# A change to a kernel

A Trainium2 kernel in raw Bass. Each change is traced through the code before it is run; then its result is given, and at the end why.

## The inputs

From the reference program:

~~~python
D_MODEL = 1024
BATCH = 1
SEQ = 512
DEPTH = 1
RET_HEADS = 8
RET_DK = 64
RET_DV = 128
RET_CHUNK = 128
DIFF_HEADS = 8
DIFF_DK = 64
DIFF_DV = 2 * DIFF_DK
Q_BLOCK = 128
EPS = 1e-6
RET_QK = RET_HEADS * RET_DK
RET_V = RET_HEADS * RET_DV
DIFF_QK = DIFF_HEADS * 2 * DIFF_DK
DIFF_V = DIFF_HEADS * DIFF_DV
IN_SPLITS = (RET_QK, RET_QK, RET_V, RET_V, DIFF_QK, DIFF_QK, DIFF_V, DIFF_V, D_MODEL, D_MODEL)
N_IN = 2 * RET_QK + 2 * RET_V + 2 * DIFF_QK + 2 * DIFF_V + 2 * D_MODEL
D_MIX = D_MODEL
A_HEAD_DIM = 64
A_HEADS = (D_MIX // 2) // A_HEAD_DIM
A_WIDTH = A_HEADS * A_HEAD_DIM
DILATED_PATTERNS = ((128, 1), (512, 4), (2048, 16))
BLOCK = 128
B_HEADS = 8
QK_NOPE_DIM = 64
QK_ROPE_DIM = 32
V_HEAD_DIM = (D_MIX - A_WIDTH) // B_HEADS
B_WIDTH = B_HEADS * V_HEAD_DIM
Q_LORA_RANK = 256
KV_LORA_RANK = 128
ROPE_THETA = 10000.0
REL_BUCKETS = 32
REL_MAX_DISTANCE = 2048
IN_COLS = sum(IN_SPLITS_2)
_drawn_inputs = setup_inputs
def setup_inputs(seed=0):
    out = dict(first_inputs(seed))
    for name, value in second_inputs(seed + 1).items():
        if name != "x":
            out[name + "_2"] = value
    return out
def setup_inputs(seed=0):
    import zlib
    import numpy as np
    out = dict(_drawn_inputs(seed))
    spreads = {}
    factors = {'norm_g': 3.206,
     'ret_norm_g': 8.0,
     'diff_q_norm_g': 8.0,
     'diff_k_norm_g': 8.0,
     'diff_lq1': 200.0,
     'diff_lk1': 53.648,
     'diff_lq2': 8.0,
     'diff_lk2': 8.0,
     'diff_sub_norm_g': 8.0,
     'rel_bias_2': 8.0,
     'norm_gain_2': 6.105,
     'a_q_gain_2': 8.0,
     'a_k_gain_2': 8.0,
     'q_c_gain_2': 8.0,
     'kv_c_gain_2': 8.0,
     'qn_gain_2': 8.0,
     'qr_gain_2': 8.0,
     'kn_gain_2': 8.0,
     'kr_gain_2': 8.0}
    for name, (base, spread) in spreads.items():
        noise = np.random.default_rng([zlib.crc32(name.encode()), seed]).standard_normal(out[name].shape)
        drawn = base * np.exp(spread * noise) if base else spread * noise
        out[name] = __import__('jax').numpy.asarray(drawn.astype(out[name].dtype))
    for name, factor in factors.items():
        out[name] = (out[name] * factor).astype(out[name].dtype)
    return out
~~~

## The kernel

This version passes the check below. Parts that the changes do not touch are left out, as marked.

~~~python
from contextlib import ExitStack
import numpy as np
import concourse.bass as bass
from concourse import mybir
F32 = mybir.dt.float32
F32R = mybir.dt.float32r
I32 = mybir.dt.int32
ALU = mybir.AluOpType
ACT = mybir.ActivationFunctionType
AX = mybir.AxisListType
P = 128
S = 512
D = 1024
TT = S // P
KD = D // P
EPS = 1e-6
MASKED = -1.0e30
RH, RDK, RDV = 8, 64, 128
H, DK, DV = 8, 64, 128
# ... lines 20 to 24 left out
MLA_K = NOPE + ROPE
# ... lines 26 to 28 left out
TOP = 3.0e38
Z_CQ, Z_KCAT, Z_QLAT = 1536, 1536, 2304
# ... lines 31 to 53 left out
GROUPS = plan()
NG = len(GROUPS)
NK = [g[3] for g in GROUPS]
SLAB0 = [sum(NK[:i]) for i in range(NG)]
# ... lines 58 to 61 left out
BY_ACT = [g[4] in ("copy", "copykv", "tanh") for g in GROUPS]
G_RET_OUT, G_DIFF_OUT, G_OUT, G_LAYER2, G_UQ, G_UKV, G_OUT2 = 8, 20, 22, 24, 27, 30, 34
G_ROW, G_LAM, G_RET0, G_RET, G_LAT, G_CT, G_VALUES, G_GATES = 1, 2, 3, 4, 24, 26, 29, 32
G_QD, G_DIFF, G_DIFF0, G_DIFF1 = 10, 13, 13, 19
HEAD_NORM = {10: 0, 11: 1024, 14: 512, 15: 1536, 25: 0, 26: 512}
# ... lines 67 to 80 left out
        return 36 + 22 * (v - DIFF_SECOND + 1) // (DIFF_THIRD - DIFF_SECOND)
    return min(86, 58 + 28 * (v - DIFF_THIRD + 1) // (DIFF_LAST - DIFF_THIRD))
# ... lines 83 to 89 stand in the diff
    if v < HEADS_FIRST:
        return 0
    if v < HEADS_SECOND:
        return 9 * (v - HEADS_FIRST + 1) // (HEADS_SECOND - HEADS_FIRST)
# ... lines 94 to 99 stand in the diff
    return in_diff(g) or in_heads(g)
def turn_at(n):
    p, c = divmod(n + 5, 4)
    if not 1 <= p < H:
        return None
    if p < H // 2:
        return (p, c - 2) if c >= 2 else None
# ... lines 107 to 116 stand in the diff
    return in_diff(g) and g - 1 in HEAD_NORM and g - 1 > G_DIFF
NORMED_INPUT = [g[0] in ("w_in", "w_in_2") for g in GROUPS]
def shape_constants():
# ... lines 120 to 135 left out
    count = sum(((dd % r == 0) & (dd // r <= w // r)).astype(int) for w, r in ((128, 1), (512, 4), (2048, 16)))
# ... lines 137 to 148 left out
def build(nc, a):
    with ExitStack() as ctx:
        def sb(name, shape, dt, scope=ctx):
            return scope.enter_context(nc.sbuf_tensor(name, shape, dt))
        def sem(name):
            return ctx.enter_context(nc.semaphore(name))
# ... lines 155 to 166 left out
        with ExitStack() as scope:
            z_sb = sb("z_sb", [P, TT, 3072], F32, scope)
# ... lines 169 to 180 left out
        gateT = o_sb[:, :, :].rearrange("p t d -> p (t d)").rearrange("p (k s) -> p k s", k=KD)
        qT = sb("qT", [P, 4, S], F32)
        kT = sb("kT", [P, 4, S], F32)
        with ExitStack() as scope:
            cT_hi = sb("cT_hi", [P, 3, S], F32R, scope)
            cT_lo = sb("cT_lo", [P, 3, S], F32R, scope)
            rms_row = sb("rms_row", [P, S], F32, scope)
# ... lines 188 to 190 left out
        pT = sb("pT", [P, 2, 2, S], F32)
        bias = sb("bias", [P, 3, S], F32)
        dist = sb("dist", [P, S], F32)
        tmp = sb("tmp", [P, 2, 512], F32)
# ... lines 195 to 207 left out
        nmax = sb("nmax", [P, 2, 32], F32)
# ... lines 209 to 215 left out
        squares_2 = [gateT[:, i, :] for i in (0, 1, 4, 5)]
# ... lines 217 to 219 left out
        probs = sgd_sb[:, :, :].rearrange("p t d -> p (t d)").rearrange("p (n j s) -> p n j s", n=4, j=2)
# ... lines 221 to 224 left out
        Z = [ctx.enter_context(nc.psum_tensor(f"Z{i}", [P, 512], F32)) for i in range(4)]
        A = [ctx.enter_context(nc.psum_tensor(f"A{i}", [P, 512], F32)) for i in range(4)]
        kdec_c, qdec_c, chunk_c, freq_c = small[:, 0:8], small[:, 8:16], small[:, 16:20], small[:, 20:36]
        rms_ready, rms_mm, rms_in_row = sem("rms_ready"), sem("rms_mm"), sem("rms_in_row")
        pair_out, pair_gated, pair_hi, pair_lo = sem("pair_out"), sem("pair_gated"), sem("pair_hi"), sem("pair_lo")
        h_turned, h_qk, h_mm, h_max, h_exp = sem("h_turned"), sem("h_qk"), sem("h_mm"), sem("h_max"), sem("h_exp")
        h_inv, h_scaled, h_pt, h_pt_out, h_o = sem("h_inv"), sem("h_scaled"), sem("h_pt"), sem("h_pt_out"), sem("h_o")
# ... lines 232 to 240 left out
        hi_ready, lo_ready, slab_used, z_ready = sem("hi_ready"), sem("lo_ready"), sem("slab_used"), sem("z_ready")
        z_by_act, z_by_dve, th_ready, th_used = sem("z_by_act"), sem("z_by_dve"), sem("th_ready"), sem("th_used")
# ... lines 243 to 252 left out
        s_mm, s_max, s_exp, s_comb = sem("s_mm"), sem("s_max"), sem("s_exp"), sem("s_comb")
# ... lines 254 to 259 left out
        act_evacs = [sum(4 for g in range(n) if BY_ACT[g]) for n in range(NG + 1)]
# ... lines 261 to 266 left out
        def slab_freed(eng, s):
            g = GROUP_OF[s]
            if s == SLAB0[g] + NK[g] - 1:
                eng.wait_ge(z_ready, 4 * (g + 1))
# ... lines 271 to 277 left out
        def diff_probs(j, n, w):
            return x_sb[:, n % 4, 512 * j:512 * j + w]
# ... lines 280 to 296 left out
        def head_source(p, c):
            if p < H // 2:
                return z_sb[:, :, 512 * c + P * p:512 * c + P * (p + 1)]
            c0 = (Z_KCAT if c % 2 else Z_QLAT) + MLA_K * (2 * (p - H // 2) + c // 2)
            return z_sb[:, :, c0:c0 + MLA_K]
        def head_rows(p, j):
            return slice(DK * j, DK * (j + 1)) if p < H // 2 else slice(0, MLA_K)
        def head_slot(p, j):
            return 2 * (p % 2) + (j if p >= H // 2 else 0)
        def head_values(p, j, kb):
            if p < H // 2:
# ... lines 308 to 313 stand in the diff
            if p < 3:
                return gateT[:, 4 + p, :]
            return z_sb[:, p - 3, 0:512] if p < 7 else z_sb[:, 0, 512:1024]
# ... lines 317 to 320 left out
        def _(sp):
# ... lines 322 to 354 left out
            sp.dma_start(lam_v[:, :, :], a["lam_vectors"].to_broadcast([P, 4, DK])).then_inc(d_loaded, 16)
            sp.dma_start(pos_i[:, :], a["positions"]).then_inc(d_loaded, 16)
            for c in range(5, len(CHUNKS)):
# ... lines 358 to 365 left out
                    for t in range(TT):
                        sp.dma_start(x_sb[:, t, :], a["x"][0, P * t:P * (t + 1), :]).then_inc(x_again, 16)
# ... lines 368 to 374 stand in the diff
                            sp.wait_ge(rms_ready, 2)
                        else:
                            sp.wait_ge(h_max, 8 * (p - 1))
                        for j in range(2):
                            v = bias_dram[2 * p + j, 0:S]
                            shifted = bass.AP(tensor=v.tensor, offset=640 * (2 * p + j), ap=[[1, P], [1, S]])
                            slot = 2 * (p % 2) + j
                            sp.dma_start(head_bias(slot), shifted).then_inc(dil_in[slot], 16)
                chunk(c)
            for i in range(2):
                for t in range(TT):
                    sp.wait_ge(z_by_dve, dve_evacs[NG - 2 + i] + t + 1)
# ... lines 387 to 390 left out
        def _(act):
            count = {"t": 0, "th": 0, "acc": 0}
# ... lines 393 to 403 left out
            def take(g, t):
                _, _, width, _, kind, arg = GROUPS[g]
                if kind != "gateT":
                    act.wait_ge(z_ready, 4 * g + t + 1)
                if kind == "copy":
                    if g == G_RET_OUT + 2 and t == 0:
                        act.wait_ge(z_by_dve, dve_evacs[G_RET_OUT + 2])
                    if g == 0:
                        act.copy(z_ret[:, t, 0:512], Z[t][:, :]).then_inc(z_by_act, 1)
                    elif NORMED_INPUT[g]:
                        layer = int(g >= G_LAYER2)
                        act.wait_ge(rms_ready, layer + 1)
                        act.activation((z_ret if g < G_RET else z_sb)[:, t, arg:arg + width], Z[t][:, 0:width], ACT.Copy,
                                       scale=rms[:, layer, 0, t:t + 1]).then_inc(z_by_act, 1)
                    else:
                        act.copy(z_sb[:, t, arg:arg + width], Z[t][:, 0:width]).then_inc(z_by_act, 1)
                elif kind == "copykv":
                    act.copy(m_sb[:, t, arg:arg + width], Z[t][:, 0:width]).then_inc(z_by_act, 1)
                elif kind == "tanh":
                    act.activation(tanh_of(g)[:, t, arg:arg + width], Z[t][:, :], ACT.Tanh,
                                   scale=rms[:, 0, 1, t:t + 1]).then_inc(z_by_act, 1)
                elif kind == "gate_d":
                    if t >= 2:
                        act.wait_ge(z_by_dve, dve_evacs[g] + t - 1)
                    elif g == G_DIFF:
                        act.wait_ge(th_used, 8)
                    else:
                        act.wait_ge(z_by_dve, dve_evacs[G_DIFF] + t + 3)
                    act.activation(tmp[:, t % 2, :], Z[t][:, :], ACT.Tanh,
                                   scale=rms[:, 0, 1, t:t + 1]).then_inc(gd_tanh, 1)
                elif kind in ("gate", "gateT"):
                    if kind == "gateT":
                        if count["th"] > 2 * TT:
                            act.wait_ge(th_used, count["th"] - 1)
                        act.wait_ge(z_by_dve, dve_evacs[g] + t + 1)
                        act.activation(tmp[:, t % 2, :], gateT[:, arg // P + t, :], ACT.Tanh,
                                       scale=0.5).then_inc(th_ready, 1)
                    else:
                        if count["th"] >= TT:
                            act.wait_ge(th_used, count["th"] - TT + 1)
                        act.activation(gate_th[:, t, :], Z[t][:, :], ACT.Tanh,
                                       scale=rms[:, 0, 1, t:t + 1]).then_inc(th_ready, 1)
                    count["th"] += 1
# ... lines 447 to 470 left out
            def latent_square(q):
                what, i = LATENT_SQUARES[q]
                if what == "k":
                    act.wait_ge(z_by_act, act_evacs[G_UKV + 2])
                elif q == 0:
                    act.wait_ge(z_by_act, act_evacs[G_UQ + 2])
                if q >= 2:
                    act.wait_ge(lat_summed, q - 1)
                if what == "k":
                    src = m_sb[:, i, :].rearrange("p (h e) -> p h e", h=H)[:, :, 0:NOPE]
                    dst = tmp[:, q % 2, :].rearrange("p (h e) -> p h e", h=H)
                else:
                    t, half = divmod(i, 2)
                    src = z_sb[:, t, Z_QLAT + 384 * half:Z_QLAT + 384 * (half + 1)]
                    dst = tmp[:, q % 2, 0:384]
                act.activation(dst, src, ACT.Square).then_inc(lat_square, 1)
            def retention(stage):
                def turned_q(p):
                    act.wait_ge(r_t, turn_job("q", p) + 1)
                    for hh in range(2):
                        rows = slice(RDK * hh, RDK * (hh + 1))
# ... lines 492 to 505 left out
                for p in range(1, pairs + 1) if stage == KD else ():
                    if p + 1 < pairs:
                        turned_k(p + 1)
                    for hh in range(2):
                        h = 2 * (p - 1) + hh
                        act.wait_ge(r_i, 2 * p)
                        act.copy(o_sb[:, :, RDV * h:RDV * (h + 1)],
                                 Z[hh][:, :].rearrange("p (t e) -> p t e", t=TT)).then_inc(r_xe, 1)
# ... lines 514 to 523 left out
            def diff():
                N = 4 * H
                for n in range(N + 4):
                    h, i = divmod(n, 4)
                    if n < N:
                        for j in range(2):
                            act.wait_ge(s_max, 2 * n + j + 1)
# ... lines 531 to 537 left out
                    if i == 2 and n >= 6:
                        hd = (n - 6) // 4
                        act.wait_ge(o_mm, 4 * hd + 4)
                        for t in range(TT):
                            c = 32 + H * t + hd
                            act.activation(prob[:, 1, 0, P * t:P * (t + 1)], A[3][:, DV * t:DV * (t + 1)], ACT.Square,
                                           accum_out=stat[:, c:c + 1]).then_inc(o_squared, 1)
                    yield
            def heads_turned(p, c):
                K, slot = (P, head_slot(p, 0)) if p < H // 2 else (MLA_K, head_slot(p, c // 2))
                gain = cols[0:K, 37 + c:38 + c] if p < H // 2 else cols[0:K, 39 + c % 2:40 + c % 2]
                bank = A[3] if turn_number(p, c) == 1 else A[2]
                act.wait_ge(h_turned, turn_number(p, c) + 1)
                act.activation((kT if c % 2 else qT)[0:K, slot, :], bank[0:K, :], ACT.Copy, scale=gain).then_inc(h_qk, 1)
# ... lines 552 to 558 stand in the diff
                        p = SPLIT_STEP[n]
                        act.wait_ge(pair_gated, p + 1)
                        act.wait_ge(z_ready, 4 * G_GATES if p < 3 else 4 * G_OUT2)
                        act.copy(pair_split(p)[0], o_raw(p)).then_inc(pair_hi, 1)
                def exps(n, j):
                    w = P * (n % 4 + 1)
                    act.wait_ge(h_max, 2 * n + j + 1)
                    act.activation(probs[:, n % 4, j, 0:w], probs[:, n % 4, j, 0:w], ACT.Exp, bias=nmax[:, j, n:n + 1],
# ... lines 567 to 580 left out
                split(N + 3)
                yield
# ... lines 583 to 600 stand in the diff
                hi(s + 3)
                if g == G_DIFF0 and k == 1:
# ... lines 603 to 606 left out
                for t in range(TT):
                    for _ in range(diff_due(v + t) - diff_due(v + t - 1)):
                        next(steps)
# ... lines 610 to 622 left out
            steps, head_steps = diff(), heads()
# ... lines 624 to 675 left out
        def _(pool):
# ... lines 677 to 681 left out
            count = {"sq": 0}
# ... lines 683 to 689 left out
            def square(src, width, bufs=squares_1):
                q, n = count["sq"], len(bufs)
                if q >= n:
                    pool.wait_ge(sq_used, q - n + 1)
                dst = bufs[q % n][:, 0:width]
                if len(src.shape) == 3:
                    dst = dst.rearrange("p (t e) -> p t e", t=src.shape[1])
                pool.tensor_tensor(dst, src, src, ALU.mult).then_inc(sq_ready, 1)
                count["sq"] += 1
            def retention(stage):
# ... lines 700 to 708 left out
                if stage == 0:
                    pool.wait_ge(c_loaded, 32)
                    pool.wait_ge(z_by_act, 16)
# ... lines 712 to 714 left out
                for p in range(1, RH // 2 + 1) if stage == KD else ():
                    if p + 1 < RH // 2:
                        decayed_keys(p + 1)
                    for hh in range(2):
# ... lines 719 to 724 stand in the diff
                    pool.wait_ge(sq_used, RH + TT * len(HEAD_NORM))
                rope = q4[:, :, :, NOPE:MLA_K]
                half = ROPE // 2
                t1, t2 = rope[:, :, :, 0:half], rope[:, :, :, half:ROPE]
                a1, a2 = (gateT[:, i, :].rearrange("p (t h f) -> p t h f", t=TT, h=H) for i in range(2))
# ... lines 730 to 746 left out
            def diff_bias(h):
                if h >= 2:
                    pool.wait_ge(s_max, 8 * (h - 1))
# ... lines 750 to 753 left out
            def diff():
                N = 4 * H
# ... lines 756 to 768 left out
            def heads():
                N = 4 * H
# ... lines 771 to 783 left out
                def low(n):
                    if n in SPLIT_STEP:
# ... lines 786 to 788 left out
                        pool.tensor_tensor(lo_, o_raw(p), hi_, ALU.subtract).then_inc(pair_lo, 1)
# ... lines 790 to 802 left out
            def heads_slot(g, k, steps):
                v = heads_slot_of(g, k)
                lo(SLAB0[g] + k + 3)
                for t in range(TT):
                    for _ in range(heads_due(v + t) - heads_due(v + t - 1)):
                        next(steps)
                    if v + t in ROTATIONS:
                        latent_queries(ROTATIONS[v + t])
            def diff_slot(g, k, steps):
# ... lines 812 to 815 left out
                for half in range(2):
                    if normed_in(g) and k < 2:
                        c0, t = HEAD_NORM[g - 1], 2 * k + half
                        pool.wait_ge(z_by_act, act_evacs[g - 1] + t + 1)
                        square(z_sb[:, t, c0:c0 + 512], 512, squares_d)
                    for _ in range(diff_due(v + 2 * half + 1) - diff_due(v + 2 * half - 1)):
                        next(steps)
            steps, head_steps = diff(), heads()
            for g in range(NG + 1):
# ... lines 825 to 834 stand in the diff
                    retention(KD)
                if in_diff(g):
                    for k in range(KD):
                        diff_slot(g, k, steps)
                    continue
                if in_heads(g):
                    for k in range(NK[g]):
                        heads_slot(g, k, head_steps)
                    continue
                for k in range(3, n):
# ... lines 845 to 847 left out
                    if g and g - 1 in HEAD_NORM and k < 7:
                        c0, t = HEAD_NORM[g - 1], k - 3
                        pool.wait_ge(z_by_act, act_evacs[g - 1] + t + 1)
                        square(z_sb[:, t, c0:c0 + 512], 512, squares_2 if g >= G_LAYER2 else squares_1)
        @block.vector
        def _(dve):
# ... lines 854 to 858 left out
            count = {"t": 0, "sq": 0, "th": 0}
# ... lines 860 to 936 left out
            def take(g, t):
                _, _, width, _, kind, arg = GROUPS[g]
                if BY_ACT[g]:
                    return
                zt = Z[t][:, :]
                if kind == "gate_d":
                    dve.wait_ge(gd_tanh, arg // 512 * TT + t + 1)
                    if g == G_DIFF and t == 0:
                        dve.wait_ge(t_lo, TURN0[G_RET_OUT] + KD)
                    dve.scalar_tensor_tensor(o_sb[:, t, arg:arg + 512], tmp[:, t % 2, :], 1.0, zt, ALU.add,
                                             ALU.mult).then_inc(z_by_dve, 1)
                    return
                if kind == "gate":
                    count["th"] += 1
                    dve.wait_ge(th_ready, count["th"])
                    th = gate_th[:, t, :]
                    dve.scalar_tensor_tensor(th, th, 1.0, zt, ALU.add, ALU.mult).then_inc(z_by_dve, 1)
                    if t == TT - 1:
                        dve.wait_ge(o_normed, 4)
                        for u in range(TT):
                            dve.wait_ge(z_by_dve, dve_evacs[g] + u + 1)
                            o = o_sb[:, u, arg:arg + 512]
                            dve.scalar_tensor_tensor(o, o, rms[:, 0, 0, u:u + 1], gate_th[:, u, :], ALU.mult,
                                                     ALU.mult).then_inc(th_used, 1)
                    return
                dve.wait_ge(z_ready, 4 * g + t + 1)
                if kind == "mix":
                    dve.scalar_tensor_tensor(m_sb[:, t, arg:arg + 512], sg_sb[:, t, arg:arg + 512], 1.0, zt,
                                             ALU.add, ALU.mult).then_inc(z_by_dve, 1)
                elif kind == "mixadd":
                    dve.scalar_tensor_tensor(gate_th[:, t, :], tanh_of(g)[:, t, arg:arg + 512], 1.0, zt,
                                             ALU.add, ALU.mult).then_inc(z_by_dve, 1)
                    if t == TT - 1:
                        for u in range(TT):
                            dve.wait_ge(z_by_dve, dve_evacs[g] + u + 1)
                            m = m_sb[:, u, arg:arg + 512]
                            dve.tensor_tensor(m, m, gate_th[:, u, :], ALU.add).then_inc(gated, 1)
                elif kind == "residual":
                    if g == G_OUT and t == 0:
# ... lines 976 to 998 stand in the diff
                dve.wait_ge(o_out, n)
                sums = stat[:, 32:64].rearrange("p (t h) -> p t h", t=TT)[:, :, n - H // 2:n]
                link(dve.tensor_scalar(rs_a[:, 0:16].rearrange("p (t h) -> p t h", t=TT), sums, 1.0 / DV, EPS,
                                       ALU.mult, ALU.add))
# ... lines 1003 to 1014 left out
            def scale_heads():
                dve.wait_ge(sq_used, count["sq"])
# ... lines 1017 to 1022 left out
            def retention():
                def states(p):
# ... lines 1025 to 1027 left out
                    for c in range(3):
                        src = (A[3], A[3], A[2])[c]
                        for hh in range(2):
                            rows = slice(RDK * hh, RDK * (hh + 1))
                            add = src[rows, 256 * (c % 2) + P * hh:256 * (c % 2) + P * (hh + 1)]
# ... lines 1033 to 1048 left out
                for p in range(pairs + 1):
# ... lines 1050 to 1062 left out
                    if p:
                        for hh in range(2):
# ... lines 1065 to 1068 left out
                            dve.scalar_tensor_tensor(o, Z[2 + hh][:, P:S].rearrange("p (t e) -> p t e", t=3),
                                                     qdec_c[:, h:h + 1], o, ALU.mult, ALU.add).then_inc(r_o, 1)
# ... lines 1071 to 1074 left out
            def diff():
                N = 4 * H
                for n in range(N + 4):
                    h, i = divmod(n, 4)
                    if 1 <= n < N + 1:
                        dve.wait_ge(s_exp, 2 * n)
                        dve.reciprocal(rinv[:, n - 1, 0:2], rsum[:, n - 1, 0:2]).then_inc(s_inv, 1)
                    if n < N:
                        w = P * (i + 1)
                        if i == 0:
                            dve.wait_ge(bias_r, h + 1)
# ... lines 1086 to 1094 stand in the diff
                        dve.wait_ge(p_t, m + 1)
                        if m >= 2:
                            dve.wait_ge(o_mm, m - 1)
                        dve.tensor_copy(pT[:, 0, m % 2, 0:wm], A[2][:, 0:wm]).then_inc(p_out, 1)
                    if i == 3 and n >= 7:
                        hd = h - 1
                        dve.wait_ge(o_squared, TT * (hd + 1))
                        if hd % (H // 2) == 0:
                            dve.wait_ge(z_by_dve, dve_evacs[(G_DIFF0 + 4 if hd else G_DIFF0) + 1])
# ... lines 1104 to 1106 left out
                    if 1 <= n < N + 1:
# ... lines 1108 to 1111 left out
                        dve.scalar_tensor_tensor(p0, p0, rinv[:, m, 0:1], diff_probs(1, m, wm), ALU.mult,
                                                 ALU.add).then_inc(s_comb, 1)
# ... lines 1114 to 1135 left out
            def heads():
                N = 4 * H
                def scores(n, j):
                    p, i = divmod(n, 4)
                    w = P * (i + 1)
                    slot = 2 * (p % 2) + j
                    if i == 0 and p < H // 2:
                        dve.wait_ge(dil_in[slot], 16 * (p // 2 + 1))
                    if n == 4 * (H // 2) and j == 0:
                        dve.wait_ge(causal_in, 16)
# ... lines 1146 to 1160 stand in the diff
                    if 0 <= n - 2 < N:
                        turned_probs(n - 2, 0)
                    if 1 <= n < N + 1:
# ... lines 1164 to 1167 left out
                    if 0 <= n - 2 < N:
                        turned_probs(n - 2, 1)
                    if n + 1 < N:
                        scores(n + 1, 0)
# ... lines 1172 to 1182 stand in the diff
                    for _ in range(heads_due(v + t) - heads_due(v + t - 1)):
                        next(steps)
# ... lines 1185 to 1194 stand in the diff
                n = TT * heads * half
                a1, a2 = (scr[:, i, 0:n].rearrange("p (t h f) -> p t h f", t=TT, h=heads) for i in range(2))
# ... lines 1197 to 1205 left out
            def latent_start():
# ... lines 1207 to 1216 left out
                dve.tensor_scalar(angles[:, 64:128], angles[:, 64:128], 1.5707963267948966, None,
                                  ALU.add).then_inc(trig_in, 1)
# ... lines 1219 to 1240 left out
            def latent_sums(q):
                what, i = LATENT_SQUARES[q]
                dve.wait_ge(lat_square, q + 1)
                if what == "k":
                    view = tmp[:, q % 2, :].rearrange("p (h e) -> p h e", h=8)
                    dve.tensor_reduce(k_sums[:, 8 * i:8 * i + 8], view, AX.X, ALU.add).then_inc(lat_summed, 1)
                else:
                    view = tmp[:, q % 2, 0:384].rearrange("p (h e) -> p h e", h=4)
                    dve.tensor_reduce(stat[:, 4 * i:4 * i + 4], view[:, :, 0:NOPE], AX.X, ALU.add)
                    dve.tensor_reduce(stat[:, 32 + 4 * i:36 + 4 * i], view[:, :, NOPE:MLA_K], AX.X,
                                      ALU.add).then_inc(lat_summed, 1)
# ... lines 1252 to 1265 left out
            dve.memset(tmp[:, 0, 0:256], 0.0).then_inc(warm, 1)
# ... lines 1267 to 1270 left out
            link(dve.tensor_scalar(cols[:, 37:38], cols_in[:, 37:38], DK ** -0.5, None, ALU.mult))
            link(dve.tensor_scalar(cols[:, 39:40], cols_in[:, 39:40], MLA_K ** -0.5, None, ALU.mult))
            dve.engine_nop().then_inc(cols_ready, 1)
            steps = diff()
# ... lines 1275 to 1281 stand in the diff
                        diff_slot(g, k, steps, norms)
# ... lines 1283 to 1289 stand in the diff
                        x_low(k)
                if g == G_ROW:
# ... lines 1292 to 1305 left out
                if g == G_ROW:
# ... lines 1307 to 1312 left out
                    for part in (ret_queries(0), ret_queries(1)):
                        for hh in range(2):
                            rows = slice(RDK * (1 - hh), RDK * (2 - hh))
# ... lines 1316 to 1321 left out
                    dve.tensor_tensor(bias_row[:, 512:640], A[1][0:H, 0:128], logc[:, 512:640],
                                      ALU.add).then_inc(row_ready, 1)
                if g == G_RET:
                    dve.wait_ge(lam_exps, 1)
                    link(dve.tensor_tensor(lam[:, 1:2], lam[:, 3:4], lam[:, 2:3], ALU.subtract))
                    dve.tensor_scalar(lam[:, 0:1], lam[:, 1:2], -LAM_INIT, None, ALU.add).then_inc(lam_ready, 1)
# ... lines 1328 to 1334 left out
        def _(pe):
            count = {"t": 0}
# ... lines 1337 to 1348 left out
            def retention(stage):
# ... lines 1350 to 1401 left out
                for p in range(1, pairs + 1) if stage == KD else ():
# ... lines 1403 to 1406 left out
                    pe.wait_ge(z_by_act, act_evacs[G_RET + 1])
# ... lines 1408 to 1432 left out
            def diff_turn(w, i):
                c0 = 1024 * i + P * w
# ... lines 1435 to 1438 left out
                for t in range(TT):
                    last = pe.transpose(diff_qk_bank(w, i)[:, P * t:P * (t + 1)], z_sb[:, t, c0:c0 + P], ident[:, :])
                last.then_inc(qk_t, 1)
# ... lines 1442 to 1456 stand in the diff
                    if im == 0 and hm:
                        pe.wait_ge(o_out, hm)
                    if im == 0 and hm % (H // 2) == 0:
                        pe.wait_ge(z_by_act, act_evacs[G_DIFF0 + 4 if hm else G_DIFF0])
                    for kb in range(im + 1):
                        kk = slice(P * kb, P * (kb + 1))
                        last = pe.matmul(A[3][:, DV * im:DV * (im + 1)], pT[:, 0, m % 2, kk], diff_values(hm)[:, kb, :],
                                         start=kb == 0, stop=kb == im)
                    last.then_inc(o_mm, 1)
                def turn_probs(m):
# ... lines 1467 to 1472 left out
                    for kb in range(m % 4 + 1):
                        kk = slice(P * kb, P * (kb + 1))
# ... lines 1475 to 1478 left out
                for n in range(N + 4):
                    h, i = divmod(n, 4)
                    if 0 <= n - LAG < N:
                        turn_probs(n - LAG)
                    if 0 <= n - 3 < N and i != 3:
                        outputs(n - 3)
                    yield
# ... lines 1486 to 1492 stand in the diff
                    yield
            last_turn = []
            def heads_turn(p, c):
# ... lines 1496 to 1502 left out
                K = P if p < H // 2 else MLA_K
                bank = A[3] if turn_number(p, c) == 1 else A[2]
# ... lines 1505 to 1507 left out
                last_turn.append((h_qk, turn_number(p, c) + 1))
# ... lines 1509 to 1524 stand in the diff
                    pe.wait_ge(h_scaled, 2 * m + j + 1)
                    for kb in range(m % 4 + 1):
                        kk = slice(P * kb, P * (kb + 1))
# ... lines 1528 to 1545 stand in the diff
                    if 0 <= n - 2 < N:
                        turn_probs(n - 2, 0)
                    yield
                    if n + 1 < 2 * H and n % 4 == 1:
                        scores(n + 1, (0, 1))
                    elif 2 * H <= n + 1 < N:
# ... lines 1552 to 1566 stand in the diff
                half = k // 4
                if k % 4 == 0:
                    if g == G_RET_OUT:
                        pe.wait_ge(th_used, 4 * (half + 1))
                    elif g == G_DIFF_OUT:
                        pe.wait_ge(o_normed, 4 * (half + 2))
                    elif g == G_OUT:
                        pe.wait_ge(gated, 4 * (half + 1))
                    else:
                        pe.wait_ge(z_by_dve, dve_evacs[G_OUT] + 4 * (half + 1))
# ... lines 1577 to 1579 left out
            def project(g):
                _, _, width, nk, kind, _ = GROUPS[g]
                if G_RET_OUT <= g < G_RET_OUT + 2 or G_DIFF_OUT <= g < G_DIFF_OUT + 2:
                    a_hi, a_lo, k0 = oT_hi, oT_lo, 0
                elif G_UQ <= g < G_UQ + 2 or G_UKV <= g < G_UKV + 2:
                    a_hi, a_lo, k0 = cT_hi, cT_lo, 0 if g < G_UKV else 2
                else:
                    a_hi, a_lo, k0 = hT_hi, hT_lo, 0
# ... lines 1588 to 1667 left out
            steps, head_steps = diff(), heads()
# ... lines 1669 to 1710 left out
~~~

## The check

Each version is built for the chip and then run in the instruction-level simulator with its race detector on. The run must end, and the outputs must be finite and agree with the reference within bounds. A version can fail by a data race, a semaphore race, a deadlock, NaN or inf, wrong values, a read of memory that it has not written, or a refusal by the build. The simulator fills memory that was never written with NaN and refuses most reads of bytes that still belong to an earlier tile.

## Change 1, to the kernel above

~~~diff
--- before.py
+++ after.py
@@ -83,7 +83,7 @@
 def in_diff(g):
     return G_DIFF0 <= g <= G_DIFF1
 HEAD_STEPS = 3 * (4 * H + 3) + 1
-HEADS_FIRST, HEADS_SECOND, HEADS_THIRD = 18, 33, 120
+HEADS_FIRST, HEADS_SECOND, HEADS_THIRD = 20, 33, 120
 def heads_slot_of(g, k):
     return TT * (SLAB0[g] + k - SLAB0[G_VALUES])
 def heads_due(v):
@@ -94,6 +94,13 @@
     if v < HEADS_THIRD:
         return 9 + (v - HEADS_SECOND + 1)
     return min(HEAD_STEPS, 9 + HEADS_THIRD - HEADS_SECOND + 2 * (v - HEADS_THIRD + 1))
+def since_gates(g, k, t):
+    e = heads_slot_of(g, k) + t
+    for gg in (G_GATES, G_GATES + 1):
+        end = heads_slot_of(gg, KD)
+        if -TT <= e - end <= TT:
+            return gg, e - end
+    return None, None
 def in_heads(g):
     return G_VALUES <= g <= G_OUT2
 def in_steps(g):
@@ -107,10 +114,11 @@
     return p, c
 def turn_number(p, c):
     return 2 * p + c if p < H // 2 else H + 4 * (p - H // 2) + c
-QUERY_SUMS = {2 * i + 2: i for i in range(8)}
+QUERY_SUMS = {2 * i + 8: i for i in range(8)}
 KEY_SUMS = {41 + i: 8 + i for i in range(4)}
-LATENT_PIECES = (17, 19, 21, 23, 25, *range(45, 57))
-ROTATIONS = {26 + i: i for i in range(14)}
+LATENT_PIECES = (23, 25, 27, 29, 31, *range(45, 57))
+ROTATIONS = {32 + i: i for i in range(14)}
+GATE_TANH, GATE_LAST = {-2: 0, -1: 1, 1: 2, 2: 3}, {0: 0, 1: 1, 3: 2, 4: 3}
 GATE_STEP = {19: 0, 20: 1, 21: 2, 22: 3, 29: 4, 30: 5, 31: 6, 35: 7}
 SPLIT_STEP = {20: 0, 21: 1, 22: 2, 28: 3, 30: 4, 31: 5, 32: 6, 35: 7}
 def normed_in(g):
@@ -308,6 +316,18 @@
                 return z_sb[:, kb, 1024 + P * p + 64 * j:1024 + P * p + 64 * (j + 1)]
             c0 = P * (2 * (p - H // 2) + j) + NOPE
             return m_sb[:, kb, c0:c0 + 64]
+        pT_h = pT[:, :, :, :].rearrange("p j b (c s) -> p j (b c) s", c=2)
+        def turned_place(m, j):
+            p, i = divmod(m, 4)
+            if i == 0:
+                return (pT_h[:, j, 3:4, 0:P] if p % 2 else
+                        probs[:, 0, j, P:2 * P].rearrange("p (b s) -> p b s", b=1))
+            if i == 1:
+                return probs[:, 0, j, 2 * P:4 * P].rearrange("p (b s) -> p b s", b=2)
+            return pT_h[:, j, 0:i + 1, P * (i - 2):P * (i - 1)]
+        def score_columns(i, shared):
+            c0 = P if shared and i == 1 else 0
+            return slice(c0, c0 + P * (i + 1))
         def head_bias(slot):
             return bias[:, slot, :] if slot < 3 else gateT[:, 7, :]
         def o_raw(p):
@@ -368,7 +388,7 @@
                 if g == G_LAYER2 and k == 0:
                     sp.wait_ge(bias_r, H)
                     sp.dma_start(dist[:, :], a["c_causal"]).then_inc(causal_in, 16)
-                for p, at in enumerate(((G_LAYER2 + 1, 0), (G_LAYER2 + 1, 0), (G_GATES, 2), (G_GATES, 6))):
+                for p, at in enumerate(((G_LAYER2 + 1, 0), (G_LAYER2 + 1, 0), (G_GATES, 6), (G_GATES + 1, 0))):
                     if (g, k) == at:
                         if p < 2:
                             sp.wait_ge(s_max, 8 * H)
@@ -552,7 +572,7 @@
             def heads():
                 N = 4 * H
                 def pair_raw(p):
-                    act.wait_ge(h_o, 4 * p + 4)
+                    act.wait_ge(h_o, p + 1 if p < H - 1 else H + 1)
                     act.copy(o_raw(p), A[3][:, :]).then_inc(pair_out, 1)
                 def split(n):
                     if n in SPLIT_STEP:
@@ -583,18 +603,21 @@
             def heads_slot(g, k, steps):
                 v = heads_slot_of(g, k)
                 hi(SLAB0[g] + k + 3)
-                if g == G_VALUES and k < 4:
-                    latent_square(2 * k)
-                    latent_square(2 * k + 1)
                 if g == G_VALUES and k == 4:
                     heads_turned(0, 0)
                     heads_turned(0, 1)
+                if g == G_VALUES and 2 <= k < 6:
+                    latent_square(2 * k - 4)
+                    latent_square(2 * k - 3)
                 for t in range(TT):
                     if g == G_GATES and k == 0:
                         latent_square(2 * TT + t)
                     for _ in range(heads_due(v + t) - heads_due(v + t - 1)):
                         next(steps)
-                    if k == NK[g] - 1:
+                    gg, e = since_gates(g, k, t)
+                    if e in GATE_TANH:
+                        take(gg, GATE_TANH[e])
+                    if k == NK[g] - 1 and GROUPS[g][4] != "gateT":
                         take(g, t)
             def diff_slot(g, k, steps):
                 s, v = SLAB0[g] + k, TT * (KD * (g - G_DIFF0) + k)
@@ -719,6 +742,10 @@
                         h = 2 * (p - 1) + hh
                         pool.wait_ge(r_o, h + 1)
                         square(o_sb[:, :, RDV * h:RDV * (h + 1)], 512)
+            def key_square(t):
+                if 0 <= t < TT:
+                    pool.wait_ge(z_by_act, act_evacs[G_CT] + t + 1)
+                    square(z_sb[:, t, 512:1024], 512, squares_2)
             def latent_queries(step):
                 if step == 0:
                     pool.wait_ge(latent, 3)
@@ -825,10 +852,7 @@
                 n = NK[g] if g < NG else 0
                 for k in range(0 if g and in_steps(g - 1) else min(n, 3)):
                     lo(SLAB0[g] + k)
-                    if G_UQ <= g < G_UQ + 2:
-                        t = 2 * (g - G_UQ) + k
-                        pool.wait_ge(z_by_act, act_evacs[G_CT] + t + 1)
-                        square(z_sb[:, t, 512:1024], 512, squares_2)
+                    key_square(SLAB0[g] + k - SLAB0[G_UQ] - 1)
                 if g and g - 1 == G_RET0:
                     retention(0)
                 if g and g - 1 == G_RET:
@@ -976,23 +1000,19 @@
                         dve.wait_ge(x_again, 16 * TT)
                     xx = x_sb[:, t, arg:arg + 512]
                     dve.tensor_tensor(xx, xx, zt, ALU.add).then_inc(z_by_dve, 1)
-            def take_gates(g):
-                k0 = GROUPS[g][5] // P
-                for t in range(TT + 1):
-                    if t < TT:
-                        if t == 0:
-                            dve.wait_ge(rms_in_row, 1)
-                            if g > G_GATES:
-                                dve.wait_ge(pair_lo, 3)
-                        dve.wait_ge(z_ready, 4 * g + t + 1)
-                        dve.tensor_tensor(gateT[:, k0 + t, :], Z[t][:, :], rms_row[:, :], ALU.mult).then_inc(z_by_dve, 1)
-                    if t:
-                        count["th"] += 1
-                        dve.wait_ge(th_ready, count["th"])
-                        gt = gateT[:, k0 + t - 1, :]
-                        dve.scalar_tensor_tensor(gt, tmp[:, (t - 1) % 2, :], 1.0, gt, ALU.add,
-                                                 ALU.mult).then_inc(th_used, 1)
-                    yield
+            def gate_row(g, t):
+                if t == 0:
+                    dve.wait_ge(rms_in_row, 1)
+                    if g > G_GATES:
+                        dve.wait_ge(pair_lo, 3)
+                dve.wait_ge(z_ready, 4 * g + t + 1)
+                dve.tensor_tensor(gateT[:, GROUPS[g][5] // P + t, :], Z[t][:, :], rms_row[:, :],
+                                  ALU.mult).then_inc(z_by_dve, 1)
+            def gate_last(g, t):
+                count["th"] += 1
+                dve.wait_ge(th_ready, count["th"])
+                gt = gateT[:, GROUPS[g][5] // P + t, :]
+                dve.scalar_tensor_tensor(gt, tmp[:, t % 2, :], 1.0, gt, ALU.add, ALU.mult).then_inc(th_used, 1)
             def diff_heads_normed(half):
                 n = H // 2 * (half + 1)
                 dve.wait_ge(o_squared, TT * n)
@@ -1086,9 +1106,10 @@
                         if n >= 4:
                             dve.wait_ge(p_t, n - 3)
                         for j in range(2):
-                            dve.wait_ge(s_mm, 2 * n + j + 1)
-                            dve.tensor_tensor_reduce(diff_probs(j, n, w), A[j][:, 0:w], bias[:, h % 2, S - w:S], -1.0,
-                                                     TOP, ALU.add, ALU.min, nmax[:, j, n:n + 1]).then_inc(s_max, 1)
+                            dve.wait_ge(s_mm, 2 * max(n, n // 4 * 4 + 1) + j + 1)
+                            dve.tensor_tensor_reduce(diff_probs(j, n, w), A[j][:, score_columns(i, True)],
+                                                     bias[:, h % 2, S - w:S], -1.0, TOP, ALU.add, ALU.min,
+                                                     nmax[:, j, n:n + 1]).then_inc(s_max, 1)
                     if 0 <= n - LAG < N:
                         m = n - LAG
                         wm = P * (m % 4 + 1)
@@ -1146,15 +1167,17 @@
                     b = head_bias(slot)[:, w - 1::-1] if p < H // 2 else dist[:, S - w:S]
                     if n >= 4:
                         dve.wait_ge(h_pt, 2 * (n - 4) + j + 1)
-                    dve.wait_ge(h_mm, 2 * n + j + 1)
-                    dve.tensor_tensor_reduce(probs[:, n % 4, j, 0:w], A[j][:, 0:w], b, -1.0, TOP, ALU.add, ALU.min,
-                                             nmax[:, j, n:n + 1]).then_inc(h_max, 1)
+                    dve.wait_ge(h_mm, 2 * (max(n, 4 * p + 1) if p < H // 2 else n) + j + 1)
+                    dve.tensor_tensor_reduce(probs[:, n % 4, j, 0:w], A[j][:, score_columns(i, p < H // 2)], b, -1.0, TOP,
+                                             ALU.add, ALU.min, nmax[:, j, n:n + 1]).then_inc(h_max, 1)
                 def turned_probs(m, j):
-                    w = P * (m % 4 + 1)
+                    p, i = divmod(m, 4)
+                    used = p - 1 if i == 0 else p
                     dve.wait_ge(h_pt, 2 * m + j + 1)
-                    if m >= 2:
-                        dve.wait_ge(h_o, m - 1)
-                    dve.tensor_copy(pT[:, m % 2, j, 0:w], A[2][:, 0:w]).then_inc(h_pt_out, 1)
+                    if used > 0:
+                        dve.wait_ge(h_o, used)
+                    dve.tensor_copy(turned_place(m, j),
+                                    A[2][:, 0:P * (i + 1)].rearrange("p (b s) -> p b s", s=P)).then_inc(h_pt_out, 1)
                 scores(0, 0)
                 scores(0, 1)
                 for n in range(N + 3):
@@ -1172,11 +1195,9 @@
                         scores(n + 1, 1)
                     yield
                 yield
-            def heads_slot(g, k, steps, norms, gates):
+            def heads_slot(g, k, steps, norms):
                 v = heads_slot_of(g, k)
                 for t in range(TT):
-                    if k == 0 and t == 0 and g - 1 in gates:
-                        next(gates[g - 1])
                     for sums in (QUERY_SUMS, KEY_SUMS):
                         if v + t in sums:
                             latent_sums(sums[v + t])
@@ -1185,10 +1206,13 @@
                     if v + t in LATENT_PIECES:
                         next(norms)
                     if k == NK[g] - 1:
-                        if g in gates:
-                            next(gates[g])
+                        if GROUPS[g][4] == "gateT":
+                            gate_row(g, t)
                         else:
                             take(g, t)
+                    gg, e = since_gates(g, k, t)
+                    if e in GATE_LAST:
+                        gate_last(gg, GATE_LAST[e])
             def rotate(view, heads, cos, sin, scr):
                 half = ROPE // 2
                 t1, t2 = view[:, :, :, 0:half], view[:, :, :, half:ROPE]
@@ -1275,7 +1299,6 @@
             norms = {G_DIFF0 + 2: head_scale(HEAD_NORM[G_DIFF0 + 1]), G_DIFF0 + 3: head_scale(HEAD_NORM[G_DIFF0 + 2]),
                      "first": diff_heads_normed(0), "second": diff_heads_normed(1)}
             head_steps, norms2 = heads(), latent_norms()
-            gates = {g: take_gates(g) for g in (G_GATES, G_GATES + 1)}
             for g in range(NG):
                 if in_diff(g):
                     for k in range(KD):
@@ -1283,7 +1306,7 @@
                     continue
                 if in_heads(g):
                     for k in range(NK[g]):
-                        heads_slot(g, k, head_steps, norms2, gates)
+                        heads_slot(g, k, head_steps, norms2)
                     continue
                 if g == 0:
                     for k in range(KD):
@@ -1442,15 +1465,15 @@
             def diff():
                 N = 4 * H
                 def scores(n):
-                    h, i = divmod(n, 4)
-                    w, qq = P * (i + 1), slice(P * i, P * (i + 1))
+                    h = n // 4
                     pe.wait_ge(qk_out, 2 * h + 2)
                     if n:
                         pe.wait_ge(s_max, 2 * n)
-                    for j in range(2):
-                        rows = slice(DK * j, DK * (j + 1))
-                        pe.matmul(A[j][:, 0:w], qT[rows, h % 2, qq], kT[rows, h % 2, 0:w], start=True,
-                                  stop=True).then_inc(s_mm, 1)
+                    for i in (0, 1) if n % 4 == 0 else (n % 4,):
+                        for j in range(2):
+                            rows = slice(DK * j, DK * (j + 1))
+                            pe.matmul(A[j][:, score_columns(i, True)], qT[rows, h % 2, P * i:P * (i + 1)],
+                                      kT[rows, h % 2, 0:P * (i + 1)], start=True, stop=True).then_inc(s_mm, 1)
                 def outputs(m):
                     hm, im = divmod(m, 4)
                     pe.wait_ge(p_out, m + 1)
@@ -1486,7 +1509,7 @@
                     if i in (1, 2) and h + 1 < H:
                         diff_turn(h + 1, i - 1)
                         yield
-                    if n + 1 < N:
+                    if n + 1 < N and i != 0:
                         scores(n + 1)
                     if 0 <= n - 3 < N and i == 3:
                         outputs(n - 3)
@@ -1509,16 +1532,16 @@
             def heads():
                 N = 4 * H
                 def scores(n, js):
-                    p, i = divmod(n, 4)
-                    w, qq = P * (i + 1), slice(P * i, P * (i + 1))
-                    if i == 0 and 0 in js:
+                    p, shared = n // 4, n < 2 * H
+                    if n % 4 == 0 and 0 in js:
                         pe.wait_ge(h_qk, turn_number(p + 1, 0) if p + 1 < H else 8 + 4 * 4)
                     if n:
                         pe.wait_ge(h_max, 2 * n)
-                    for j in js:
-                        rows, slot = head_rows(p, j), head_slot(p, j)
-                        pe.matmul(A[j][:, 0:w], qT[rows, slot, qq], kT[rows, slot, 0:w], start=True,
-                                  stop=True).then_inc(h_mm, 1)
+                    for i in (0, 1) if shared and n % 4 == 0 else (n % 4,):
+                        for j in js:
+                            rows, slot = head_rows(p, j), head_slot(p, j)
+                            pe.matmul(A[j][:, score_columns(i, shared)], qT[rows, slot, P * i:P * (i + 1)],
+                                      kT[rows, slot, 0:P * (i + 1)], start=True, stop=True).then_inc(h_mm, 1)
                 def turn_probs(m, j):
                     if last_turn:
                         pe.wait_ge(*last_turn.pop())
@@ -1528,18 +1551,17 @@
                         last = pe.transpose(A[2][:, kk], probs[:, m % 4, j, kk], ident[:, :])
                     last.then_inc(h_pt, 1)
                     last_turn.append((h_pt_out, 2 * m + j + 1))
-                def outputs(m):
-                    p, i = divmod(m, 4)
-                    pe.wait_ge(h_pt_out, 2 * m + 2)
-                    if m == 0:
+                def outputs(p, blocks):
+                    pe.wait_ge(h_pt_out, 2 * (4 * p + blocks[-1]) + 2)
+                    if p == 0:
                         pe.wait_ge(z_by_act, act_evacs[G_VALUES + 1])
-                    if i == 0 and p:
+                    elif blocks[0] == 0:
                         pe.wait_ge(pair_out, p)
-                    for kb in range(i + 1):
-                        kk = slice(P * kb, P * (kb + 1))
-                        for j in range(2):
-                            last = pe.matmul(A[3][64 * j:64 * (j + 1), P * i:P * (i + 1)], head_values(p, j, kb),
-                                             pT[:, m % 2, j, kk], start=kb == 0, stop=kb == i)
+                    for i in blocks:
+                        for kb in range(i + 1):
+                            for j in range(2):
+                                last = pe.matmul(A[3][64 * j:64 * (j + 1), P * i:P * (i + 1)], head_values(p, j, kb),
+                                                 turned_place(4 * p + i, j)[:, kb, :], start=kb == 0, stop=kb == i)
                     last.then_inc(h_o, 1)
                 scores(0, (0, 1))
                 for n in range(N + 3):
@@ -1552,15 +1574,20 @@
                         scores(n + 1, (0,))
                     if turn_at(n):
                         heads_turn(*turn_at(n))
-                    if n + 1 < 2 * H and n % 4 != 1:
+                    if n + 1 < 2 * H and n % 4 in (2, 3):
                         scores(n + 1, (0, 1))
                     elif 2 * H <= n + 1 < N:
                         scores(n + 1, (1,))
                     yield
                     if 0 <= n - 2 < N:
                         turn_probs(n - 2, 1)
-                    if n >= 3:
-                        outputs(n - 3)
+                    p, c = divmod(n - 6, 4)
+                    if c == 0 and 0 <= p < H - 1:
+                        outputs(p, range(4))
+                    if n == N + 1:
+                        outputs(H - 1, range(3))
+                    if n == N + 2:
+                        outputs(H - 1, (3,))
                     yield
                 yield
             def turn_when_ready(g, k):
~~~

### Trace

1. The hunks, in order.
 - Constants: HEADS_FIRST 18 to 20; new `since_gates`; QUERY_SUMS, LATENT_PIECES, ROTATIONS each six slots later; GATE_TANH and GATE_LAST tables.
 - `turned_place`, `score_columns`: new places in `pT` and in `probs[:, 0, j, 128:512]`; block 1 of the scores goes to columns 128:384 of A[j].
 - SP: bias DMAs of pairs 2 and 3 issued at later slabs.
 - ACT: `pair_raw` counts h_o per pair; latent squares moved to k 2..5; gate tanh placed by `since_gates`.
 - Pool: key squares one slab later.
 - DVE: `take_gates` split into `gate_row` and `gate_last`; score waits on s_mm/h_mm; `turned_probs` destination and h_o wait.
 - PE: scores in pairs of blocks for diff and for pairs 0..3; `outputs` once per pair, the last pair's in two calls.

2. Diff scores. PE `for i in (0, 1) if n % 4 == 0`: n=0 issues i0j0, i0j1, i1j0, i1j1, so s_mm becomes 1, 2, 3, 4. DVE n=0 waits `2 * max(n, n // 4 * 4 + 1) + j + 1`, which is 3 and 4. At 3, both writes of A[0] are complete; the fourth matmul writes A[1] only. n=1 waits 3 and 4 again and reads 128:384, width 256, as `diff_probs(j, 1, 256)` wants. `n + 1 < N and i != 0` skips n+1=1, 5, ..., so s_mm stays two per n. Scores(2) waits s_max 4: both earlier blocks are read before A[j] is rewritten. Middle: n=16 waits s_max 32, increments to 36; DVE waits 35, 36. Last: n=31 waits s_max 62, s_mm 64. Does the second `start=True` clear harm block 0? The Trainium skill's PSUM page says that it clears bits, not data, and block 0 is a finished group. Closed.

3. Head scores. n<16 is `shared`; p < H//2 on the DVE is the same range. n%4==1, 2 and 3 issue n+1=2, 3, 4 mod 4, and n%4==0 issues nothing; for n+1 ≥ 16 the j's go separately as before. h_mm at n=4: 9..12, DVE waits 11 and 12. n=15: 31, 32. n=16: `2*n+j+1` = 33, 34, not shared. PE waits h_max 2n before each. No gap or double count.

4. Turned places. `pT_h` merges b (stride 512) and c (stride 256), giving four blocks of 256 columns. i=2 uses blocks 0..2, columns 0:128; i=3 uses blocks 0..3, columns 128:256; i=0 of odd p uses block 3, columns 0:128. These are disjoint. Even p's i=0 takes probs slot 0 columns 128:256; i=1 takes 256:512. Do raw scores hit these? Slot 0 is n%4==0, w=128, so scores and exps write 0:128 only. Copy shapes: [P, i+1, 128] on both sides; PSUM in, SBUF out, legal on VectorE. PE reads `[:, kb, :]`, [P, 128], each written by the copy first. Any other owners of slot 0's tail inside sgd_sb during the second layer would be in lines left out.

5. Can a turned block be overwritten too early? outputs(p) runs at PE n=4p+6, after turn_probs(4p+4, 1). So DVE writes i=0 of p+1 before outputs(p): it waits `h_o` ≥ p, and its place alternates, so head p's copy survives. The same place two heads earlier was read by outputs(p-1), h_o = p. Blocks i ≥ 1 of p+1 wait h_o p+1, and come at n=4p+7 or later. p=0: used is 0, no wait; the earlier reader of pT is diff on PE, and h_pt comes from a later PE transpose. The TensorE page has MATMULs complete in program order. Closed.

6. Deadlock among these? outputs(p) waits h_pt_out 8p+8; turn_probs(4p+4, 1) has already waited 8p+9 through last_turn. DVE turned(4p+5, 0) waits outputs(p), whose own wait is pair_out p, from ACT reading head p-1, four n's back. Last: n=30 outputs(6), h_o 7; n=33 outputs(7, range(3)) waits 62 and pair_out 7, h_o 8; n=34 outputs(7, (3,)) waits 64, h_o 9. `pair_raw(7)` waits H + 1 = 9; the others wait p + 1. At n=34, p=7 fails `p < H - 1`, so there is no repeat. Accumulation groups: j=0 and j=1 lie in different quadrants, and each i finishes before the next starts.

7. Gates. With slab counts 8 (values), 1, 1 (UKV), 8, 8, the gate ends are v=72 and 104. For group 32: gate_row at 68..71, tanh t=0..3 at 70, 71, 73, 74, gate_last at 72, 73, 75, 76. ACT's count starts at 8: t=2 waits th_used 9, which is gate_last 0 at 72; t=3 waits 10, gate_last 1 at 73. tmp[t%2] is thus read before reuse. Group 33: count 12 waits th_used 11, long met; gate_last ends at 108. tanh t waits `z_by_dve, dve_evacs[g] + t + 1`, from gate_row. Every one of these waits points to an earlier slot. Z[t] is evacuated by v=71, before group 33 needs it.

8. Are gates late for their users? GATE_STEP 19 is due 60, about v=83, past 76; step 29 is about v=113, past 108. gate_row(33, 0) waits pair_lo 3, from `SPLIT_STEP` 22, about v=93, before v=100. The exact th_used waits in Pool's gating are left out, but the counter keeps its meaning and total.

9. Latent pieces. ACT squares 0,1 at k=2 (v=8); DVE sums q at 2q+8: 8, 10, ..., 22. ACT square q waits lat_summed q-1, so square 2 at k=3 wants sum 0, at v=8. At k=4 ACT does heads_turned first, then squares 4 and 5; DVE stands at v=16 for square 4. Would PE's turn of (0,1) need DVE past v=16? First head work is at v≥20, and the turn needs normalised z_sb from before; its wait lines are left out, and the old code demanded it at the same k=4. Norm pieces begin at 23, after sum 7 at 22; rotations begin at 32, after piece 31, and end at 45, before MLA turns near v=56 and gate_row at 68 that reuses gateT rows 0 and 1.

10. Key squares. UQ has 2 slabs per group: arguments -1, 0 (g=27), 1, 2 (g=28), 3 then 4, 5 (g=29). Guard `0 <= t < TT` leaves exactly four, in order, with `act_evacs[G_CT] + t + 1`. Key 3 now follows lo of the first values slab, which at most needs an early UQ slab used by PE; nothing printed makes that PE work need the DVE's key sum. No cycle shows.

11. Bias DMAs. Pair 2 waits h_max 8 before overwriting slots 0 and 1; pair 3 waits 16: reads done. DVE needs pair 2 near v=45, relative slab 11, while SP issues it on reaching relative slab 16. SP must run about five slabs ahead: ACT and Pool already convert slab s+3, and SP fills the ring ahead of them, so SP likely runs about eight ahead, placing the issue near v=32, just after h_max reaches 8. Pair 3: slab 18, needed near relative slab 14. The same margin applies. The ring's exact depth is left out, so this is likely rather than proved.

12. Weighing. No certain fault was met. The riskiest new access is the early i=0 turned block; alternating places and `dve.wait_ge(h_o, used)` close it. Remaining doubt: unseen owners of sgd_sb's tail, the SP lookahead, and unseen waits on h_o. The forecast is a pass.

Verdict before the run: it passes the check (chance of passing: 80 in 100).

### Result

The version passed the check. It also gave the right result on a Trainium2 chip.

## Why change 1 passed

A near version failed with a data race:

~~~text
PsumBankConflict: PSUM bank conflict (core 0): DVE READ(A0) and the earlier PE WRITE(A0) both use PSUM bank 4, partitions 0-31, and nothing orders them: the earlier instruction is PE instruction #1452 and engine DVE is only synchronized with PE instructions through #1450.
Prior Instruction I-6487 :  PE Matmult out=[dt.float32@A0_set+128:[[512, 128], [1, 256]]] in=[dt.float32@kT_set:[[2048, 64], [1, 256]], dt.float32@qT_set+128:[[2048, 64], [1, 128]]] start_tensor_calc=True stop_tensor_calc=True tile_size=(64, 128) tile_position=(0, 0)  update:S[s_mm]++1
[cut]
~~~

From that version to this one:

~~~diff
--- before.py
+++ after.py
@@ -1107,5 +1107,5 @@
                             dve.wait_ge(p_t, n - 3)
                         for j in range(2):
-                            dve.wait_ge(s_mm, 2 * n + j + 1)
+                            dve.wait_ge(s_mm, 2 * max(n, n // 4 * 4 + 1) + j + 1)
                             dve.tensor_tensor_reduce(diff_probs(j, n, w), A[j][:, score_columns(i, True)],
                                                      bias[:, h % 2, S - w:S], -1.0, TOP, ALU.add, ALU.min,
@@ -1168,5 +1168,5 @@
                     if n >= 4:
                         dve.wait_ge(h_pt, 2 * (n - 4) + j + 1)
-                    dve.wait_ge(h_mm, 2 * n + j + 1)
+                    dve.wait_ge(h_mm, 2 * (max(n, 4 * p + 1) if p < H // 2 else n) + j + 1)
                     dve.tensor_tensor_reduce(probs[:, n % 4, j, 0:w], A[j][:, score_columns(i, p < H // 2)], b, -1.0, TOP,
                                              ALU.add, ALU.min, nmax[:, j, n:n + 1]).then_inc(h_max, 1)
~~~

The most fragile place is the shared PSUM bank. `for i in (0, 1) if n % 4 == 0` puts two score blocks into `A[j]`, at columns 0:128 and 128:384. For n=0, PE issues block 0 for j=0 and 1, then block 1 for j=0 and 1, taking `s_mm` from 1 to 4.

The DVE waits `2 * max(n, n // 4 * 4 + 1) + j + 1`: 3 before reading `A[0]`, 4 before reading `A[1]`. So both writes to the bank have landed before block 0 is read. PE writes it again only after `pe.wait_ge(s_max, 2 * n)`, which at n=2 is 4: both blocks read.

The near version waited `2 * n + j + 1`, which is 1 at n=0, j=0. The message says the DVE is ordered with PE only through #1450, while #1452, the matmul at `A0_set+128` that increments `s_mm`, is not ordered. That is block 1, two matmuls after block 0. The columns are disjoint. The Trainium skill's PSUM page gives the rule: two engines on one bank and quadrant collide at any columns. The `h_mm` wait has the same repair for pairs 0 to 3: n=4 waits 11 and 12. That wait's own failure was not run.

The trace in hindsight. The forecast was right. Step 2 decided it: at `s_mm` 3 both writes of A[0] are complete, and "the fourth matmul writes A[1] only"; step 3 recounts the same for `h_mm`. Three details are false. Step 1, LATENT_PIECES "six slots later": only its first five entries move, and its tail `range(45, 57)` stays where it was. Step 5, "used is 0" for p=0: at i=0 `p - 1` gives -1, still no wait. Step 6, "turn_probs(4p+4, 1) has already waited 8p+9": at p=0, n=6, `heads_turn(2, 1)` comes between and appends `h_qk` 6, which that call pops; `outputs` waits 8 itself, so no harm. Step 9's MLA turn near v=56 and step 11's SP lookahead rested on left-out lines. The pass settles the doubts over sgd_sb's tail and SP for the simulator; the chip run gave the right result too.

To carry over. To carry over: when two matmul outputs are packed into one PSUM bank and quadrant and issued together, check that the reader of the first block waits for the last write to that bank and quadrant, not just for its own columns.
